# A change to a kernel

A Trainium2 kernel in raw Bass. Each change is traced through the code before it is run; then its result is given, and at the end why.

## The inputs

From the reference program:

~~~python
D_MODEL = 1024
BATCH = 1
SEQ = 1024
DEPTH = 1
DEC_BATCH = 8
DEC_SEQ = 4
PAST_LEN = 4096
PAGE_SIZE = 128
NSA_HEADS = 8
NSA_KV_HEADS = 2
NSA_GROUP = NSA_HEADS // NSA_KV_HEADS
HEAD_DIM = 64
CMP_BLOCK = 32
CMP_STRIDE = 16
CMP_HIDDEN = 2 * HEAD_DIM
SEL_BLOCK = 64
N_SEL = 16
WINDOW = 512
Q_BLOCK = 128
ROPE_THETA = 10000.0
HGRN_HEADS = 4
HGRN_DK = 128
HGRN_DV = 128
HGRN_CHUNK = 64
N_GROUPS = 4
EXPERTS_PER_GROUP = 8
N_EXPERTS = N_GROUPS * EXPERTS_PER_GROUP
TOP_K_EXPERTS = 2
D_EXPERT = 512
MOE_BLOCK = 128
NSA_WIDTH = NSA_HEADS * HEAD_DIM
KV_WIDTH = 2 * NSA_KV_HEADS * HEAD_DIM
HGRN_KW = HGRN_HEADS * HGRN_DK
HGRN_VW = HGRN_HEADS * HGRN_DV
IN_SPLITS = (NSA_WIDTH, KV_WIDTH, KV_WIDTH, KV_WIDTH, 3 * NSA_HEADS, HGRN_KW, HGRN_KW, HGRN_VW, HGRN_VW, D_MODEL, D_MODEL)
IN_WIDTH = sum(IN_SPLITS)
NORM_EPS = 1e-6
NEG = -1e9
BIG = 1e9
kernel_name = "nsa_hgrn2_hmoe_hybrid_step"
~~~

The reference program's inputs, by name, type and shape:

~~~text
x_prompt: float32 [1, 1024, 1024]
x_sample: float32 [8, 4, 1024]
cache_cmp_kv: float32 [1, 320, 128, 2, 2, 64]
cache_slc_kv: float32 [1, 320, 128, 2, 2, 64]
cache_win_kv: float32 [1, 8, 512, 2, 2, 64]
state_hgrn: float32 [1, 8, 4, 128, 128]
page_table: int32 [8, 32]
norm1: float32 [1, 1024]
w_in: float32 [1, 1024, 5400]
cmp_pe: float32 [1, 2, 32, 64]
cmp_w1: float32 [1, 2, 2048, 128]
cmp_b1: float32 [1, 2, 128]
cmp_w2: float32 [1, 2, 128, 64]
cmp_b2: float32 [1, 2, 64]
hgrn_lb_logits: float32 [2, 512]
hgrn_gnorm: float32 [1, 128]
w_proj_a: float32 [1, 512, 1024]
w_proj_b: float32 [1, 512, 1024]
w_out: float32 [1, 1024, 1024]
norm2: float32 [1, 1024]
w_router_group: float32 [1, 1024, 4]
b_router_group: float32 [1, 4]
w_router_expert: float32 [1, 4, 1024, 8]
b_router_expert: float32 [1, 4, 8]
w_exp_gate: float32 [1, 32, 1024, 512]
w_exp_up: float32 [1, 32, 1024, 512]
w_exp_down: float32 [1, 32, 512, 1024]
final_norm: float32 [1024]
~~~

## The kernel

This version passes the check below. Parts that the changes do not touch are left out, as marked.

~~~python
import math
from contextlib import ExitStack
import numpy as np
import concourse.bass as bass
from concourse import mybir
from concourse.alu_op_type import AluOpType as ALU
ACT = mybir.ActivationFunctionType
AX = mybir.AxisListType
F32 = mybir.dt.float32
I32 = mybir.dt.int32
U32 = mybir.dt.uint32
F32R = mybir.dt.float32r
P = 128
# ... lines 14 to 16 left out
NSEQ, NNEW = 8, 4
# ... lines 18 to 21 left out
HD = 64
HEADS, KVH, GRP = 8, 2, 4
KVW = 2 * KVH * HD
# ... lines 25 to 30 left out
CHW = CSTR * KVW
# ... lines 32 to 41 left out
NEG = -1e9
# ... lines 43 to 53 left out
class Kernel:
    def __init__(self, nc, ctx):
# ... lines 56 to 58 left out
        with ExitStack() as places:
            for name, words in (("ks", SEQ), ("kw", SEQ), ("qr", 2 * 4 * P)):
                for part in ("high", "low"):
                    self.attended[name, part] = places.enter_context(
                        nc.sbuf_tensor(f"{name}_{part}", [P, words], F32R))
# ... lines 64 to 77 left out
        for n, (start, tensors) in enumerate(layouts):
            with ExitStack() as places:
                if start:
                    places.enter_context(nc.sbuf_tensor(f"below{n}", [P, start], F32))
# ... lines 82 to 84 left out
        with ExitStack() as places:
            for slot in slots:
                self.expert["raw", slot] = places.enter_context(
                    nc.sbuf_tensor("e_raw%d%d" % slot, [P, KD * DE], F32))
        with ExitStack() as places:
            for slot in slots:
                self.expert["low", slot] = places.enter_context(
                    nc.sbuf_tensor("e_low%d%d" % slot, [P, KD * DE], F32R))
            for name, words in (("high0", KD * DE), ("high1", KD * DE), ("high2", KD * DE), ("x_high", 2 * D),
                                ("x_low", 2 * D), ("hid_high", 2 * DE), ("hid_low", 2 * DE)):
                self.expert[name] = places.enter_context(nc.sbuf_tensor(f"e_{name}", [P, words], F32R))
        self.arena = ctx.enter_context(nc.sbuf_tensor("arena", [P, self.words], F32))
        self.ps = ctx.enter_context(nc.psum_tensor("ps", [P, 8, 512], F32))
        self.low, self.high = 0, self.words
# ... lines 99 to 103 left out
    def buf(self, *shape, parts=P):
        n = math.prod(shape)
        a = self.arena[0:parts, self.low:self.low + n]
        self.low += n
        assert self.low <= self.high, (self.low, self.high)
        return shaped(a, shape)
# ... lines 110 to 114 left out
    def sem(self, name):
        group = self.sems[self.stages % 2]
        if self.taken == len(group):
            group.append(self.ctx.enter_context(self.nc.semaphore(name)))
        self.taken += 1
        return group[self.taken - 1]
    def pin(self, eng):
        eng.sem_inc(self.pinned, 1)
    def own_sem(self, name):
        return self.ctx.enter_context(self.nc.semaphore(name))
# ... lines 125 to 128 left out
        self.low = self.taken = 0
        self.stages += 1
    def emit(self, block):
        over = self.ctx.enter_context(self.nc.semaphore("stage_over"))
# ... lines 133 to 160 left out
def shaped(a, shape):
    if len(shape) == 1:
        return a
    names = "abcde"[:len(shape)]
    return a.rearrange(f"p ({' '.join(names)}) -> p {' '.join(names)}", **dict(zip(names, shape)))
class Steps:
    def __init__(self, eng, sem, per=0, i=0):
        self.eng, self.sem, self.per, self.i, self.n = eng, sem, per, i, 0
# ... lines 169 to 176 left out
def bc(a, axis, n):
    u = a.unsqueeze(axis)
    shape = list(u.shape)
    shape[axis] = n
    return u.broadcast_to(shape)
# ... lines 182 to 186 left out
def norm_rows(k, d, hT, w2, ident):
    nc, ps = k.nc, k.ps
    C, N = 4, 256
    W = C // 2
    raw, high, low = w2
    k.low = NORMED
# ... lines 193 to 244 left out
        step = Steps(dve, step_sem)
# ... lines 246 to 308 left out
class Before:
    def __init__(self, banks_read, weights_split, weights_used, rows_stored):
        self.banks_read, self.weights_split = banks_read, weights_split
        self.weights_used, self.rows_stored = weights_used, rows_stored
def project(k, hT, w, out, wbuf, wsplit, z, before):
    nc = k.nc
    chunks, width = ZC // ZCH, ZCH
    N, BANKS = NT, 3
    rounds = chunks // 2
    wbuf = wbuf.rearrange("p u (c n) -> p u c n", c=KD)
    high, low = (part.rearrange("p u (c n) -> p u c n", c=KD) for part in wsplit)
# ... lines 320 to 379 left out
def recurrence_row(block):
    cuts = {}
    at = 0
# ... lines 383 to 386 left out
def columns_rotary(k, d, res, hT, wbuf, wsplit, ident, rows_out, before):
# ... lines 388 to 392 left out
    high, low = (part.rearrange("p u (c n) -> p u c n", c=KD) for part in wsplit)
    NR, H2 = HEADS + 2 * KVH, HD // 2
    k.low = KD * TPAD * 2
# ... lines 396 to 403 left out
    k.low = 2 * KD * TPAD
    gate, sg = k.buf(TH, 512), k.buf(TH, 512)
    k.low = THIRD
# ... lines 407 to 482 left out
        for src, new_p, new_s in ((d["zn"][:, 512:512 + KVW], "cmp_p", "cmp_s"), (d["slc_rows"], "slc_p", "slc_s")):
# ... lines 484 to 488 left out
    def vector(dve):
        dve.sem_inc(w_split, 2)
        def split(i, u):
            n = 2 * i + u
            dve.wait_ge(w_loaded[u], 16 * i + 16)
            dve.wait_ge(multiplied, N * (n + 1))
            nc.vector.tensor_copy(high[:, u], wbuf[:, u]).then_inc(w_high, 1)
            dve.wait_ge(w_high, n + 1)
            nc.vector.tensor_tensor(low[:, u], wbuf[:, u], high[:, u].bitcast(F32), ALU.subtract).then_inc(w_split, 1)
# ... lines 498 to 520 left out
        step = Steps(dve, prep_step)
        def differences(m):
# ... lines 523 to 537 left out
            middle, end = c3[:, :, :, SUB // 2 - 1:SUB // 2], by_group[:, :, :, HGS - 1:HGS]
# ... lines 539 to 545 left out
            step(nc.vector.tensor_tensor(own["R"].rearrange("p t (g n) -> p t g n", g=HG - 1), bc(middles, 2, HG - 1),
                                         ends[:, :, 0:HG - 1].unsqueeze(3).broadcast_to([P, TH, HG - 1, HNS]),
                                         ALU.subtract))
            nc.vector.tensor_tensor(Rl, ends[:, :, HG - 1:HG].broadcast_to([P, TH, HG]), ends, ALU.subtract)
            nc.vector.tensor_scalar(own["R"], own["R"], 0.0, None, ALU.min).then_inc(diffs_ready, 1)
# ... lines 551 to 574 left out
    def tensor(pe):
        pe.sem_inc(multiplied, 2 * N)
        before.banks_read(pe)
        def chunk(i, u, thirds=range(N)):
# ... lines 579 to 587 left out
        flat = ro.rearrange("p h n -> p (h n)")
# ... lines 589 to 633 left out
            nc.scalar.activation(res["qT"][:, :, tile(i)], ps[:, 6].rearrange("p (j n) -> p j n", j=4), ACT.Copy)
            nc.scalar.activation(res["qrT"][:, :, tile(i)], ps[:, 7].rearrange("p (j n) -> p j n", j=4), ACT.Copy
                                 ).then_inc(act_copied, 1)
# ... lines 637 to 693 left out
def projections_stage(k, d, res, ident, rows_out, top):
# ... lines 695 to 697 left out
    w1, w1_high, w1_low = (shaped(places[name][:, :], (2, KD * ZCH)) for name in ("w1_raw", "w1_high", "w1_low"))
    wc, wc_high, wc_low = (shaped(places[name][:, :], (2, KD * P)) for name in ("wc_raw", "wc_high", "wc_low"))
    attention, k.high = k.high, top
    first, after_first = norm_rows(k, d, hT, w2, ident)
    k.low = NORMED
# ... lines 703 to 713 left out
class Compress:
    def __init__(self, k, d, name, halves, chunks, ident, ckT, cv, c0):
        self.k, self.d, self.ident, self.ckT, self.cv = k, d, ident, ckT, cv
        self.halves, self.chunks, self.n = halves, chunks, halves * chunks
        self.w1, self.w2 = k.buf(2, 16, P), k.buf(2, HD)
        self.b1, self.pe = k.buf(2), k.buf(2, 16)
        self.b2k, self.b2v, self.c0 = k.buf(1), k.buf(P), c0
        self.xT = k.buf(2, 8, KVH * self.n)
        self.x, self.t, self.hid = (k.buf(KVH * self.n) for _ in range(3))
        s = lambda what: k.sem(f"{name}_{what}")
        self.params_loaded, self.chunks_transposed = s("params_loaded"), s("chunks_transposed")
        self.act_copied, self.dve_copied, self.hid_summed = s("act_copied"), s("dve_copied"), s("hid_summed")
        self.cubed, self.sigmoid_ready, self.hid_ready = s("cubed"), s("sigmoid_ready"), s("hid_ready")
        self.kv_summed, self.ckv_ready, self.step = s("kv_summed"), s("ckv_ready"), s("c_step")
        self.c0_summed, self.c0_ready = s("c0_summed"), s("c0_ready")
    def sync_start(self, sp):
        d = self.d
        for to, src in ((self.w1, d["cmp_w1"].rearrange("p (c j n) -> p c j n", c=2, j=16)),
                        (self.w2, d["cmp_w2"].rearrange("p (c n) -> p c n", c=2)), (self.b1, d["cmp_b1"]),
                        (self.pe, d["pe"].rearrange("p (c j) -> p c j", c=2)), (self.b2k, d["cmp_b2k"]),
                        (self.b2v, d["cmp_b2v"].partition_broadcast(P).rearrange("p o n -> p (o n)"))):
# ... lines 735 to 758 left out
        for s2 in range(8):
# ... lines 760 to 768 left out
    def hidden(self, pe, it, c, parts=(0, 1)):
# ... lines 770 to 782 left out
    def keys_values(self, pe, it, c):
# ... lines 784 to 787 left out
        for h in range(KVH):
# ... lines 789 to 791 left out
            else:
                for b in range(self.halves):
                    rows = min(P, n - 1 - b * P)
# ... lines 795 to 800 left out
        for s2 in pieces:
# ... lines 802 to 814 left out
        step = Steps(dve, self.step, 6 + self.halves, it)
        step.n = 3 * c
# ... lines 817 to 827 left out
    def biases(self, dve, it):
        nc, ps, n = self.k.nc, self.k.ps, self.n
        step = Steps(dve, self.step, 6 + self.halves, it)
        step.n = 6
        dve.wait_ge(self.kv_summed, it * 2 + 2 + 1)
        step(nc.vector.tensor_scalar(self.ckT[:, 0:n - 1], ps[:, 6, 0:n - 1], self.b2k, None, ALU.add))
        for b in range(self.halves):
            rows = min(P, n - 1 - b * P)
# ... lines 836 to 841 left out
def prompt_compress_stage(k, d, res, ident, c0):
# ... lines 843 to 866 left out
    def vector(dve):
        comp.dve_start(dve)
        for c in range(2):
            comp.copies(dve, 0, c, range(1, 8, 2))
            comp.cube(dve, 0, c)
# ... lines 872 to 878 stand in the diff
    A = k.attended
    part = lambda name: [A[name, p][:, :] for p in ("high", "low")]
    ks, kw = part("ks"), part("kw")
    qr = [shaped(p, (2, 4, P)) for p in part("qr")]
    identR, masks, mc = A["ident"][:, :], shaped(A["masks"][:, :], (2, P)), shaped(A["mc"][:, :], (QT, P))
    pick, bd = shaped(A["pick"][:, :], (3, P)), shaped(A["bd"][:, :], (2, 4, P))
    k.low = ATTENDED
# ... lines 886 to 892 left out
    sem = lambda what: k.sem(f"p_{what}")
# ... lines 894 to 962 left out
    def sync(sp):
# ... lines 964 to 968 left out
        sp.dma_start(gates, d["zn"].rearrange("(t p) c -> p t c", p=P)[:, :, ZC - 24:ZC]).then_inc(consts_loaded, 16)
# ... lines 970 to 975 stand in the diff
                sp.dma_start(d["oaT"].rearrange("(a g n) t -> a n g t", a=KVH, g=GRP)[kv, :, :, i * P:(i + 1) * P],
                             x[kv * HD:(kv + 1) * HD, i % 2].rearrange("p (g n) -> p g n", g=GRP)
# ... lines 978 to 981 left out
    def add(eng, op, name, s):
# ... lines 983 to 985 left out
        to = acc[:, i % 2, br]
# ... lines 987 to 990 left out
        if first == last:
            op.tensor_copy(to, prob[:, s % NP]).then_inc(summed[name], 1)
        elif s == first + 1:
            op.tensor_tensor(to, prob[:, (s - 1) % NP], prob[:, s % NP], ALU.add).then_inc(summed[name], 2)
        elif s > first:
            eng.wait_ge(summed[name], summed_by[s] - 1)
# ... lines 997 to 1002 stand in the diff
            if adder[s] == "pool":
                add(pool, nc.gpsimd, "pool", s)
    def tensor(pe):
# ... lines 1006 to 1011 left out
        def bank_free(n):
            if n >= PAIRS:
                before = units[n - PAIRS]
                if before[0] == "score":
                    pe.wait_ge(probs_ready, score_number[before] + 1)
                else:
                    pe.wait_ge(units_read, other_number[before] + 1)
            return 2 * (n % PAIRS)
# ... lines 1020 to 1038 left out
                        nc.tensor.matmul(out, res["qT"][r, g, i * P:(i + 1) * P], res["ckT"][r, 0:w],
                                         start=(g == 0), stop=False)
# ... lines 1041 to 1051 left out
        def score(n, i, br, b):
# ... lines 1053 to 1059 left out
            rows = [slice(kv * HD, (kv + 1) * HD) for kv in range(KVH)]
# ... lines 1061 to 1152 left out
    def vector(dve):
        step = Steps(dve, step_sem)
# ... lines 1155 to 1162 left out
        for b in range(3):
            nc.vector.tensor_reduce(rows_of[:, 2, b:b + 1], row[:, :, b * GRP:(b + 1) * GRP], AX.XY, ALU.add)
            for kv in range(KVH):
                at = kv * HD + b * GRP
# ... lines 1167 to 1182 left out
            nc.vector.tensor_tensor(qr[1][:, i % 2], res["qrT"][:, :, i * P:(i + 1) * P], qr[0][:, i % 2].bitcast(F32),
                                    ALU.subtract).then_inc(q_low, 1)
# ... lines 1185 to 1193 left out
        def edge(n, i, br, b, place):
# ... lines 1195 to 1197 left out
            to = by_head(nm[:, i % 2])[:, :, 0:GRP] if br == CMP else parts[:, br - 1, place]
# ... lines 1199 to 1206 left out
        def diagonal(to, bank, sign):
            rows = bc(ps[:, bank, 0:P], 1, 4)
# ... lines 1209 to 1214 left out
        def finish(n, i, part):
# ... lines 1216 to 1219 left out
            elif part == 1:
                for kv in range(KVH):
                    to = scale[:, kv * HD:kv * HD + 3 * GRP].rearrange("p (b g) -> p b g", b=3)
# ... lines 1223 to 1226 left out
                for kv in range(KVH):
                    to = scale[:, kv * HD:kv * HD + 3 * GRP].rearrange("p (b g) -> p b g", b=3)
# ... lines 1229 to 1234 left out
            else:
# ... lines 1236 to 1242 left out
                dve.sem_inc(units_read, 1)
# ... lines 1244 to 1254 left out
        nc.vector.tensor_tensor(ks[1], res["ksT"][:, 0:SEQ], ks[0].bitcast(F32), ALU.subtract).then_inc(keys_low, 1)
# ... lines 1256 to 1259 left out
        for n, unit in enumerate(units):
# ... lines 1261 to 1265 left out
            while waiting and (waiting[0][0] + 2 <= n or unit == ("finish", QT - 1, 0)):
                add(dve, nc.vector, "dve", waiting.pop(0)[1])
# ... lines 1268 to 1274 stand in the diff
    UNIT, LEAD, NX, HALF = 8, 3, 5, CHW // 2
    PIECES = 2 * UNIT
# ... lines 1277 to 1293 stand in the diff
    fold, spread = k.buf(R), k.buf(P)[0:R]
    mx, mask, pm, row, nb = k.buf(NBLK), k.buf(NBLK - 1), k.buf(2), k.buf(P)[0:2], k.buf(2)
    rowmax, out, st = k.buf(R)[0:2], k.buf(2 * P + 3), k.buf(8)[0:R]
# ... lines 1297 to 1305 stand in the diff
    x_turned, x_high, x_low, x_used = sem("x_turned"), sem("x_high"), sem("x_low"), sem("x_used")
    hid_summed, cubed, tanh_ready, hid_ready = sem("hid_summed"), sem("cubed"), sem("tanh_ready"), sem("hid_ready")
    kv_summed, ckT_ready, cv_ready, q_ready = sem("kv_summed"), sem("ckT_ready"), sem("cv_ready"), sem("q_ready")
# ... lines 1309 to 1314 left out
    mask_ready, mask_spread, pm_ready, pm_turned = sem("mask_ready"), sem("mask_spread"), sem("pm_ready"), sem("pm_turned")
# ... lines 1316 to 1322 stand in the diff
    HID, SCORE, VALUE, SMALL = 4, 6, ps[:, 7, 0:256], ps[:, 7, 256:512]
    turns = [("x", j) for j in range(LEAD)]
    for b in range(NSEQ + 1):
        for n in range(PIECES):
# ... lines 1327 to 1330 left out
            if n >= 7 and b < NSEQ:
                turns.append(("keys", b, n - 7))
# ... lines 1333 to 1339 stand in the diff
        sp.wait_ge(masks_reset, 1)
        for j in range(J):
            sp.dma_start(wmask[j * R:(j + 1) * R, NNEW:NNEW + P], d["smask"][:, j * P:(j + 1) * P]).then_inc(consts_loaded, 16)
        for at in (0, NNEW + P):
            sp.dma_start(wmask[0:R, at:at + NNEW], d["smask"][:, WINDOW:]).then_inc(consts_loaded, 16)
        for to, src in ((cover, d["cover"].rearrange("p (b n) -> p b n", b=2)), (same, d["same"]),
                        (forced, d["forced"].rearrange("p (b n) -> p b n", b=2))):
            sp.dma_start(to, src).then_inc(consts_loaded, 16)
        def small(b):
            sp.dma_start(xw, d["cache_win"][b].rearrange("(p s) c -> p s c", s=4)).then_inc(small_loaded, 16)
            sp.dma_start(vnew, d["slc_rows"][new(b), P:KVW]).then_inc(small_loaded, 16)
            sp.dma_start(wnew, d["win_rows"][new(b), P:KVW]).then_inc(small_loaded, 16)
        small(0)
        for b in range(NSEQ):
# ... lines 1354 to 1357 left out
            for br in range(3):
                for h in range(KVH):
                    sp.dma_start(d["branches"][br, new(b), h * 256:(h + 1) * 256].rearrange("t (g n) -> g t n", g=GRP),
                                 o[h * 16:(h + 1) * 16, b % 2, br, h * HD:(h + 1) * HD]).then_inc(stored[b % 2], 16)
# ... lines 1362 to 1392 stand in the diff
            pool.wait_ge(pm_ready, b + 1)
            for half in range(2):
# ... lines 1395 to 1403 stand in the diff
            if b >= 2:
# ... lines 1405 to 1407 left out
            cmp_rows(b, 1)
            add_mask(b - 1)
        add_mask(NSEQ - 1)
    def tensor(pe):
        def bank_free(*item):
            if place[item] >= 4:
                kind, *of_what = turns[place[item] - 4]
                if kind == "x":
                    pe.wait_ge(x_low, of_what[0] + 1)
                elif kind == "keys":
                    pe.wait_ge(keys_copied, 9 * of_what[0] + of_what[1] + 1)
                elif of_what[1] < 2:
                    pe.wait_ge(act_pT, 2 * of_what[0] + of_what[1] + 1)
                else:
                    pe.wait_ge(dve_pT, of_what[0] + 1)
            return bank(*item)
        def turn(j):
            b, c, s2 = of(j)
            if s2 == 0:
                pe.wait_ge(xc_loaded[c], 32 * b + 32)
            to = ps[:, bank_free("x", j)].rearrange("p (n h) -> p h n", h=KVH)
# ... lines 1429 to 1440 stand in the diff
            for part in range(2):
                n = KVH * (CN - part)
                ins = split_matmul(nc, ps[:, HID + c, 0:n], [a[c][:, part * UNIT + s2] for a in w1],
                                   [a[:, j % NX, KVH * part:KVH * part + n] for a in (xh, xl)],
                                   start=(s2 + part == 0), stop=(s2 + part == UNIT))
            ins.then_inc(x_used, 1)
            if s2 == UNIT - 1:
                pe.wait_ge(x_used, j + 1)
                pe.sem_inc(hid_summed, 1)
        def keys_values(b, c):
# ... lines 1451 to 1453 left out
            if c == 1:
                pe.wait_ge(out_copied, b)
                pe.wait_ge(mask_read, b + 1)
            for h in range(KVH):
# ... lines 1458 to 1460 left out
                else:
                    for half in range(2):
                        rows = min(P, SCMP - half * P)
# ... lines 1464 to 1466 left out
        def quarters(b, lo, keys):
            for j in range(J):
                ins = nc.tensor.matmul(ps[j * R:(j + 1) * R, SCORE, lo:lo + keys(j).shape[1]], qr[:, b], keys(j),
                                       start=True, stop=True)
            return ins
        def turn_keys(b, g):
            if g == 0:
# ... lines 1474 to 1480 stand in the diff
                ins = nc.tensor.transpose(ps[:, to, m * P:(m + 1) * P], keys, ident)
            ins.then_inc(keys_turned, 1)
        def key_scores(b, half):
# ... lines 1484 to 1488 left out
            quarters(b, 0, lambda j: kT[:, (4 * half + j) * 512:(4 * half + j + 1) * 512]).then_inc(scores_ready, 1)
        def window_scores(b):
# ... lines 1491 to 1495 left out
            quarters(b, NNEW + P, lambda j: stash["kwT"][:, mine]).then_inc(scores_ready, 1)
        def scores_of_blocks(b):
            pe.wait_ge(ckT_ready, b + 1)
            if b == 0:
                pe.wait_ge(q_ready, 1)
            nc.tensor.matmul(SMALL[0:R, 0:SCMP], q[:, b], ckT[:, 0:SCMP], start=True, stop=True).then_inc(cmp_scores, 1)
        def turn_cmp_probs(b):
            pe.wait_ge(cmp_probs, b + 1)
            nc.tensor.transpose(SMALL[:, 0:R], p[:, 0:P], ident[0:R, 0:R])
            nc.tensor.transpose(SMALL[0:SCMP - P, R:2 * R], p[:, P:SCMP], ident[0:R, 0:R]).then_inc(cmp_turned, 1)
# ... lines 1506 to 1512 left out
        def same_heads(b):
            pe.wait_ge(imp_ready, b + 1)
            nc.tensor.matmul(SMALL[0:R, 0:NBLK], same, imp, start=True, stop=True).then_inc(same_summed, 1)
        def spread_mask(b):
            if b == 0:
                pe.wait_ge(folds_ready, 1)
# ... lines 1519 to 1535 left out
        def turn_probs(b):
            for half in range(2):
                pe.wait_ge(probs_ready, 3 * b + 2 + half)
                to = bank_free("probs", b, half)
                for m in range(4):
                    n = half * 4 + m
                    ins = nc.tensor.transpose(ps[:, to, m * P:(m + 1) * P], s[:, n * P:(n + 1) * P], ident)
                ins.then_inc(probs_turned, 1)
            to = bank_free("probs", b, 2)
            nc.tensor.transpose(ps[:, to, 0:P], s[:, SELW:SELW + P], ident)
            nc.tensor.transpose(ps[0:NNEW, to, P:2 * P], s[:, 2 * 512:SELW], ident)
            nc.tensor.transpose(ps[0:NNEW, to, 2 * P:3 * P], s[:, SELW + P:ALLW], ident).then_inc(probs_turned, 1)
# ... lines 1548 to 1554 stand in the diff
                    nc.tensor.matmul(VALUE[j * R:(j + 1) * R, 0:P], pT[:, n, j * R:(j + 1) * R], xs[:, n // 4, at:at + P],
                                     start=(n == 0), stop=(n == 7 and j > 0))
            nc.tensor.matmul(VALUE[0:R, 0:P], pnT[:, 0, 0:R], vnew, start=False, stop=True)
            for j in range(J):
                nc.tensor.matmul(VALUE[j * R:(j + 1) * R, P:2 * P], pwT[:, j * R:(j + 1) * R], xw[:, j, P:KVW],
                                 start=True, stop=(j > 0))
            nc.tensor.matmul(VALUE[0:R, P:2 * P], pnT[:, 1, 0:R], wnew, start=False, stop=True).then_inc(pv_summed, 1)
        def fold_out(b):
            pe.wait_ge(out_copied, b + 1)
            pe.wait_ge(cmp_out_read, b + 1)
            nc.tensor.matmul(ps[0:R, SCORE, 0:2 * P + 3], fold, out, start=True, stop=True).then_inc(folded, 1)
        for j in range(LEAD):
            turn(j)
        for b in range(NSEQ + 1):
            for n in range(PIECES):
# ... lines 1570 to 1604 left out
                        same_heads(b)
                        key_scores(b, 1)
# ... lines 1607 to 1613 stand in the diff
            act.wait_ge(x_turned, j + 1)
            if j >= NX:
# ... lines 1616 to 1620 left out
        def copy_keys(b, g):
            if g == 0:
                act.wait_ge(scores_ready, 3 * b)
                act.wait_ge(w1_split, 2)
# ... lines 1625 to 1647 left out
                                     ).then_inc(act_pT, 1)
        def copy_out(b):
# ... lines 1650 to 1657 stand in the diff
                if b < NSEQ and j + LEAD < NSEQ * PIECES:
                    copy_high(j + LEAD)
# ... lines 1660 to 1675 left out
                        copy_scores(b, 1)
                if b and n == 9:
# ... lines 1678 to 1700 stand in the diff
                dve.wait_ge(x_used, j - NX + 1)
            nc.vector.tensor_tensor(xl[:, j % NX], ps[:, bank("x", j)], xh[:, j % NX].bitcast(F32), ALU.subtract
                                    ).then_inc(x_low, 1)
        def cube(b, c):
# ... lines 1705 to 1707 left out
            step(nc.vector.tensor_scalar(x, ps[:, HID + c], c0[:, c:c + 1], None, ALU.add))
# ... lines 1709 to 1721 left out
        def values_of_blocks(b):
            dve.wait_ge(kv_summed, 2 * b + 2)
            dve.wait_ge(cmp_out_summed, b)
            for half in range(2):
                rows = min(P, SCMP - half * P)
# ... lines 1727 to 1730 left out
        def window(b):
# ... lines 1732 to 1735 left out
            nc.vector.tensor_tensor(s[:, 2 * 512:ALLW], ps[:, SCORE, 0:P + 2 * NNEW], wmask, ALU.add).then_inc(win_read, 1)
# ... lines 1737 to 1770 left out
        def maxima(b):
            dve.wait_ge(mask_spread, b + 1)
            nc.vector.tensor_copy(mask, SMALL[:, 0:NBLK - 1]).then_inc(mask_read, 1)
            dve.wait_ge(mask_read, b + 1)
            step(nc.vector.tensor_tensor(mx[:, 0:NBLK - 1], mx[:, 0:NBLK - 1], mask, ALU.add))
            nc.vector.tensor_reduce(pm[:, 0:1], mx, AX.X, ALU.max).then_inc(pm_ready, 1)
# ... lines 1777 to 1784 left out
        def copy_cmp_out(b):
# ... lines 1786 to 1788 left out
            nc.vector.tensor_copy(o[:, b % 2, 0], ps[0:R, SCORE, 0:P]).then_inc(cmp_out_read, 1)
# ... lines 1790 to 1793 left out
        def final(b):
            dve.wait_ge(folded, b + 1)
            step(nc.vector.tensor_copy(st[:, 3:6], ps[0:R, SCORE, 2 * P:2 * P + 3]))
# ... lines 1797 to 1799 left out
            for br in (1, 2):
# ... lines 1801 to 1806 stand in the diff
            for n in range(PIECES):
# ... lines 1808 to 1813 stand in the diff
                        window(b - 1)
# ... lines 1815 to 1849 left out
class Lower:
    def __init__(self, k, d, name):
        self.k, self.d = k, d
        self.logits, self.lb, self.lbc = k.buf(2, HH), k.buf(HH), k.buf(HH)
        self.loaded, self.exp, self.diff = (k.sem(f"{name}_lb_{w}") for w in ("loaded", "exp", "step"))
# ... lines 1855 to 1866 left out
def hgrn_prompt_stage(k, d, ident):
    nc, ps = k.nc, k.ps
    rows = [k.buf(HH, HROW) for _ in range(QT)]
# ... lines 1870 to 1872 left out
    S, osq, tri, ss = k.buf(HH, P), k.buf(HH, P), k.buf(P), k.buf(2, 3, HH)
    sem = lambda what: k.sem(f"hp_{what}")
# ... lines 1875 to 1880 left out
    flat = lambda a: a.rearrange("p h n -> p (h n)")
# ... lines 1882 to 1928 left out
    def tensor(pe):
        def inside(i):
# ... lines 1931 to 1936 left out
            for h in range(HH):
# ... lines 1938 to 1945 left out
                for a in range(2):
                    for g in range(HG):
                        at = g * HGS + a * SUB
# ... lines 1949 to 2022 left out
def merge_stage(k, d, ident, route):
# ... lines 2024 to 2026 left out
    N = NSMP
# ... lines 2028 to 2031 left out
    g8, e8, top, idx, idf = k.buf(8), k.buf(8), k.buf(2, 8), k.buf(2, 8), k.buf(2, 8)
# ... lines 2033 to 2037 left out
    k.low = base
    x, x2, h2, sq, h2T = k.buf(D), k.buf(D), k.buf(D), k.buf(D), k.buf(KD, P)
    mg = k.buf(2, KD, P)
    k.low = base = base + 2 * 4 * D
    wo = k.buf(KD, D)
    k.low = base
# ... lines 2044 to 2049 left out
    S = k.buf(HH, NSEQ, DK)
    reset, tri, seqmask, gn = k.buf(HH * N), k.buf(N)[0:N], k.buf(NSEQ)[0:N], k.buf(DK)[0:N]
    ss, gcol = k.buf(3, HH)[0:N], k.buf(N)
    flat = lambda a: a.rearrange("p h n -> p (h n)")
    rows = slice(SEQ, SEQ + N)
    sem = lambda what: k.sem(f"m_{what}")
# ... lines 2056 to 2068 left out
    sem = lambda what: k.sem(f"hs_{what}")
# ... lines 2070 to 2150 left out
        for to, src in ((flat(v), d["zh"][rows, 0:512]), (flat(hg), d["zh"][rows, 512:1024])):
            act.dma_start(to, src).then_inc(v_loaded, 16)
        for to, src in ((reset, d["reset4"]), (tri, d["blocktri"]), (seqmask, d["seqmask"])):
# ... lines 2154 to 2182 left out
        nc.scalar.activation(flat(kh), flat(qh), ACT.Exp, scale=-1.0).then_inc(exps, 1)
# ... lines 2184 to 2190 left out
        for to, src in ((wr, d["w_router"].rearrange("p (c n) -> p c n", c=KD)),
                        (br_, d["b_router"].partition_broadcast(P).rearrange("p o n -> p (o n)")),
                        (g2, d["norm2"].partition_broadcast(P).rearrange("p o n -> p (o n)")),
                        (iota, d["iota"][:, 0:NE])):
# ... lines 2195 to 2326 left out
        for half in range(2):
# ... lines 2328 to 2337 left out
    def vector(dve):
# ... lines 2339 to 2342 left out
        step = Steps(dve, step_sem)
        merging = Steps(dve, merge_step)
        def keys():
# ... lines 2346 to 2408 left out
        def merge(n):
# ... lines 2410 to 2412 left out
            for s in range(2):
                at = g * W3 if g < 2 else 0
# ... lines 2415 to 2500 left out
    iota, valid, before, ones = k.buf(NE), k.buf(NT), k.buf(P), k.buf(P)
    hot, a, rank = k.buf(2, NT, NE), k.buf(NT, NE), k.buf(NT, NE)
    tmp, r, lim = k.buf(2, NT, NE), k.buf(2, NT), k.buf(EPG)
    more, upto, start, one = k.buf(NE), k.buf(NE), k.buf(NE), k.buf(NE)
# ... lines 2505 to 2513 left out
        for to, src in ((iota, d["iota"][:, 0:NE]), (valid, d["valid"]), (before, d["before"]), (lim, d["limits"]),
                        (tbl, d["block_ids"]), (token, d["token_ids"])):
# ... lines 2516 to 2530 left out
        flat = a.rearrange("p t e -> p (t e)")
# ... lines 2532 to 2534 left out
        step = Steps(dve, step_sem)
# ... lines 2536 to 2593 left out
        step(nc.vector.scalar_tensor_tensor(out=r, in0=rb, scalar=-float(P), in1=r, op0=ALU.mult, op1=ALU.add))
        step(nc.vector.scalar_tensor_tensor(out=alt, in0=blk, scalar=float(P), in1=r, op0=ALU.mult, op1=ALU.add))
        step(nc.vector.scalar_tensor_tensor(out=scat, in0=r, scalar=float(NB + 1), in1=blk, op0=ALU.mult,
                                            op1=ALU.add))
# ... lines 2598 to 2603 left out
def experts_stage(k, d, ident, blocks):
    nc, ps = k.nc, k.ps
    FJ = DE // P
    HALF = KD * DE // 2
    raw, low = ([[k.expert[part, (m, u)][:, :] for u in range(2)] for m in range(3)] for part in ("raw", "low"))
# ... lines 2609 to 2611 left out
    k.low = SPLIT
    x, y, sg, hid = k.buf(2, D), k.buf(2, D), k.buf(2, DE), k.buf(2, DE)
    src, index = k.buf(NB + 1), k.buf(2)
# ... lines 2615 to 2650 left out
        def step(eng, before, block, after):
            if after:
                load(GATE, *after)
                load(UP, *after)
            load(DOWN, *block)
# ... lines 2656 to 2716 left out
        def step(eng, before, block, after):
            gate(*block)
            turn_hid(*before)
            up(*block)
            if after:
                turn(*after)
            down(*before)
# ... lines 2724 to 2763 left out
        def step(eng, before, block, after):
            sigmoid(*block)
            copy_hid(*before)
            if after:
                weight_high(GATE, *after)
                copy_x(*after)
                weight_high(UP, *after)
            store(*before)
            weight_high(DOWN, *block)
# ... lines 2773 to 2818 left out
        def step(eng, before, block, after):
            gated(*block)
            split_hid(*before)
            if after:
                weight_low(GATE, *after)
            hidden(*block)
            if after:
                split_x(*after)
                weight_low(UP, *after)
            weight_low(DOWN, *block)
# ... lines 2829 to 2832 left out
def combine_stage(k, d, route, gather, rows_out):
# ... lines 2834 to 2838 left out
    rows = [k.own_sem(f"f_rows_loaded{n}") for n in range(3)]
    step_sem, summed, squared, rooted, y_ready, stored = (
        k.sem(f"f_{w}") for w in ("step", "summed", "squared", "rooted", "y_ready", "stored"))
# ... lines 2842 to 2865 left out
    def vector(dve):
        step = Steps(dve, step_sem)
        def total(t):
            if t % G == 0:
                dve.wait_ge(x_loaded[t // G], 16)
                dve.wait_ge(rows[t // G], 32 * G)
# ... lines 2872 to 2885 left out
def build(nc, d, upto=99):
    with ExitStack() as ctx:
# ... lines 2888 to 2890 left out
        ident = k.keep(P)
        rows_out = ctx.enter_context(nc.semaphore("kv_rows_stored"))
        route, gather, blocks = k.keep(NT, 4), k.keep(2, NT), k.keep(NB + 2)
        stash = {"qT": k.keep(4, NSMP), "qrT": k.keep(4, NSMP), "ksT": k.keep(NSMP), "kwT": k.keep(NSMP)}
        c0 = k.keep(2)
        top = k.high
# ... lines 2897 to 2908 stand in the diff
            lambda: experts_stage(k, d, ident, blocks),
# ... lines 2910 to 2915 left out
def release(k, high):
    k.high = high
# ... lines 2918 to 2926 left out
def shape_constants(np):
# ... lines 2928 to 2933 left out
    for b in range(QT):
# ... lines 2935 to 2938 left out
        end = np.arange(PCMP)[None] * CSTR + CBLK - 1
# ... lines 2940 to 2950 left out
    same = ((r[:, None] % NNEW == r[None] % NNEW) & (r[:, None] // 16 == r[None] // 16)).astype(f)
# ... lines 2952 to 3031 left out
~~~

## The check

Each version is built for the chip and then run in the instruction-level simulator with its race detector on. The run must end, and the outputs must be finite and agree with the reference within bounds. A version can fail by a data race, a semaphore race, a deadlock, NaN or inf, wrong values, a read of memory that it has not written, or a refusal by the build. The simulator fills memory that was never written with NaN and refuses most reads of bytes that still belong to an earlier tile.

## Change 1, to the kernel above

~~~diff
--- before.py
+++ after.py
@@ -872,7 +872,46 @@
             comp.gelu(dve, 0, c)
         comp.biases(dve, 0)
     k.stage(sync=sync, tensor=tensor, scalar=scalar, vector=vector)
-def prompt_stage(k, d, res, stash, ident):
+class Ahead:
+    def __init__(self, k, end):
+        at = 28672
+        self.kT = k.arena[:, at:at + KVH * 16 * P]
+        at += KVH * 16 * P
+        self.xc = shaped(k.arena[:, at:at + CHW], (2, CHW // 2))
+        at += CHW
+        self.pages, self.lane = k.arena[:, at:at + 2 * NSEQ], k.arena[:, at + 2 * NSEQ:at + 2 * NSEQ + 1]
+        at += 2 * NSEQ + 1
+        self.chunk_f, self.chunk = (shaped(k.arena[:, at + m * 6 * NSEQ:at + (m + 1) * 6 * NSEQ], (3, 2 * NSEQ)) for m in (0, 1))
+        self.over = at + 12 * NSEQ
+        assert self.over <= end
+        self.w1_raw = self.kT.rearrange("p (c j n) -> p c j n", c=2, j=16)
+        self.w1_loaded, self.pages_loaded = k.own_sem("s_w1_loaded"), k.own_sem("s_pages_loaded")
+        self.chunk_ready, self.xc_loaded = k.own_sem("s_chunk_ready"), [k.own_sem(f"s_xc_loaded{u}") for u in range(2)]
+    def load_weights(self, sp, d):
+        sp.dma_start(self.w1_raw, d["cmp_w1"].rearrange("p (c j n) -> p c j n", c=2, j=16)).then_inc(self.w1_loaded, 16)
+    def rows(self, nc, d, to, b, c):
+        for half in range(2):
+            at = 2 * b + half
+            nc.gpsimd.indirect_dma_start(
+                to[:, half], None, d["cache_cmp"].rearrange("r (c n) -> (r c) n", c=2),
+                bass.IndirectOffsetOnAxis(ap=self.chunk[:, c, at:at + 1].bitcast(I32), axis=0)).then_inc(self.xc_loaded[c], 16)
+    def number_rows(self, nc, pool, d):
+        pages, lane, chunk_f, ready = self.pages, self.lane, self.chunk_f, self.chunk_ready
+        pool.dma_start(pages.bitcast(I32), d["pages"]).then_inc(self.pages_loaded, 16)
+        pool.dma_start(lane, d["lane8"]).then_inc(self.pages_loaded, 16)
+        pool.wait_ge(self.pages_loaded, 32)
+        nc.gpsimd.tensor_copy(chunk_f[:, 2], pages.bitcast(I32)).then_inc(ready, 1)
+        pool.wait_ge(ready, 1)
+        nc.gpsimd.tensor_scalar(chunk_f[:, 2], chunk_f[:, 2], 8.0, lane, ALU.mult, ALU.add).then_inc(ready, 1)
+        pool.wait_ge(ready, 2)
+        for c in range(2):
+            ins = nc.gpsimd.tensor_scalar(chunk_f[:, c], chunk_f[:, 2], 2.0, float(c), ALU.mult, ALU.add)
+        ins.then_inc(ready, 1)
+        pool.wait_ge(ready, 3)
+        whole = lambda a: a.rearrange("p a n -> p (a n)")
+        nc.gpsimd.tensor_copy(whole(self.chunk).bitcast(I32), whole(chunk_f)).then_inc(ready, 1)
+        pool.wait_ge(ready, 4)
+def prompt_stage(k, d, res, stash, ident, ahead):
     assert SEQ // SBLK == NSEL
     nc, ps = k.nc, k.ps
     CMP, SEL, WIN = range(3)
@@ -970,6 +1009,7 @@
         sp.wait_ge(zeroed, 1)
         with sp.Fori(NE, NB) as b:
             sp.dma_start(d["yb"][tile(b), :], zero).then_inc(cleared, 16)
+        ahead.load_weights(sp, d)
         for i in range(QT):
             sp.wait_ge(x_ready, i + 1)
             for kv in range(KVH):
@@ -997,6 +1037,8 @@
             op.tensor_tensor(to, to, prob[:, s % NP], ALU.add).then_inc(summed[name], 1)
     def gpsimd(pool):
         nc.gpsimd.memset(zero, 0.0).then_inc(zeroed, 1)
+        ahead.number_rows(nc, pool, d)
+        ahead.rows(nc, d, ahead.xc, 0, 0)
         for name, first in (("qT", SEQ), ("qrT", SEQ), ("ksT", SEQ), ("kwT", SEQ + WINDOW)):
             nc.gpsimd.tensor_copy(stash[name], res[name][..., first:first + NSMP])
         for s in range(len(scores)):
@@ -1268,7 +1310,7 @@
             if unit[0] != "score":
                 {"full": full, "edge": edge, "turn": turn, "finish": finish}[unit[0]](n, *unit[1:])
     k.stage(sync=sync, tensor=tensor, scalar=scalar, vector=vector, gpsimd=gpsimd)
-def sample_stage(k, d, stash, ident, c0):
+def sample_stage(k, d, stash, ident, c0, ahead):
     nc, ps = k.nc, k.ps
     R, CN, J = KVH * GRP * NNEW, 2 * P, 4
     SELW, ALLW = 2 * 512 + NNEW, 2 * 512 + P + 2 * NNEW
@@ -1277,17 +1319,18 @@
     w1 = [[shaped(k.sampled[f"w1_{part}{c}"][:, :], (16, P)) for c in range(2)] for part in ("high", "low")]
     xh, xl = (shaped(k.sampled[f"x_{part}"][:, :], (NX, 512)) for part in ("high", "low"))
     k.low = SAMPLED
-    kT = k.buf(KVH * 16 * P)
-    w1_raw = kT.rearrange("p (c j n) -> p c j n", c=2, j=16)
-    xc, xs_pair, xw = k.buf(2, 2, HALF), k.buf(2, 2, CHW), k.buf(4, KVW)
+    kT, w1_raw = ahead.kT, ahead.w1_raw
+    xc, xs_even = [ahead.xc, k.buf(2, HALF)], k.buf(2, CHW)
     w2, b2k, b2v = k.buf(2, HD), k.buf(1), k.buf(P)
     x, t, hid = (k.buf(KVH * CN) for _ in range(3))
     ckT, cv = k.buf(CN), k.buf(2 * P)
+    k.low = ahead.over
+    xs_pair, xw = [xs_even, k.buf(2, CHW)], k.buf(4, KVW)
     s, pT, pwT, pnT = k.buf(ALLW), k.buf(8, P), k.buf(P), k.buf(2, P)[0:NNEW]
     wT, wmask = k.buf(WINDOW), k.buf(P + 2 * NNEW)
     q, qr = k.buf(NSEQ, R), k.buf(NSEQ, R)
     vnew, wnew = k.buf(P)[0:NNEW], k.buf(P)[0:NNEW]
-    pages, lane, chunk_f, chunk = k.buf(NSEQ * 2), k.buf(1), k.buf(3, NSEQ * 2), k.buf(3, NSEQ * 2)
+    chunk = ahead.chunk
     p, pcT = k.buf(CN)[0:R], k.buf(2, R)
     cover, same, forced = k.buf(2, NBLK), k.buf(R)[0:R], k.buf(2, NBLK)[0:R]
     imp, score, top = k.buf(NBLK)[0:R], k.buf(3, NBLK)[0:R], k.buf(2, 8)[0:R]
@@ -1297,9 +1340,8 @@
     o = k.buf(2, 3, P)[0:R]
     sem = lambda what: k.sem(f"s_{what}")
     params_loaded, consts_loaded, masks_reset = sem("params_loaded"), sem("consts_loaded"), sem("masks_reset")
-    w1_loaded, w1_high, w1_split = sem("w1_loaded"), sem("w1_high"), sem("w1_split")
-    chunk_ready, pages_loaded = sem("chunk_ready"), k.own_sem("s_pages_loaded")
-    xc_loaded = [k.own_sem(f"s_xc_loaded{u}") for u in range(2)]
+    w1_loaded, w1_high, w1_split = ahead.w1_loaded, sem("w1_high"), sem("w1_split")
+    xc_loaded = ahead.xc_loaded
     xs_loaded = [k.own_sem(f"s_xs_loaded{u}") for u in range(2)]
     small_loaded, dve_step = sem("small_loaded"), sem("step")
     stored = [sem(f"stored{u}") for u in (0, 1)]
@@ -1316,7 +1358,7 @@
     row_ready, row_turned, nb_ready, masked = sem("row_ready"), sem("row_turned"), sem("nb_ready"), sem("masked")
     probs_ready, probs_turned, act_pT, dve_pT = sem("probs_ready"), sem("probs_turned"), sem("act_pT"), sem("dve_pT")
     pv_summed, out_copied, folded, out_ready = sem("pv_summed"), sem("out_copied"), sem("folded"), sem("out_ready")
-    folds_ready, mask_read = sem("folds_ready"), sem("mask_read")
+    folds_ready, mask_read, q_zeroed = sem("folds_ready"), sem("mask_read"), sem("q_zeroed")
     flat = lambda a: a.rearrange("p a n -> p (a n)")
     new = lambda b: bass.ds(b * NNEW + SEQ, NNEW)
     of = lambda j: (j // PIECES, j // UNIT % 2, j % UNIT)
@@ -1333,7 +1375,6 @@
     place = {item: n for n, item in enumerate(turns)}
     bank = lambda *item: place[item] % 4
     def sync(sp):
-        sp.dma_start(w1_raw, d["cmp_w1"].rearrange("p (c j n) -> p c j n", c=2, j=16)).then_inc(w1_loaded, 16)
         for to, src in ((w2, d["cmp_w2"].rearrange("p (c n) -> p c n", c=2)), (b2k, d["cmp_b2k"]),
                         (b2v, d["cmp_b2v"].partition_broadcast(P).rearrange("p o n -> p (o n)"))):
             sp.dma_start(to, src).then_inc(params_loaded, 16)
@@ -1362,31 +1403,13 @@
         for u in (0, 1):
             sp.wait_ge(stored[u], 96 * (NSEQ // 2))
     def gpsimd(pool):
-        pool.dma_start(pages.bitcast(I32), d["pages"]).then_inc(pages_loaded, 16)
-        pool.dma_start(lane, d["lane8"]).then_inc(pages_loaded, 16)
-        nc.gpsimd.memset(wmask, NEG).then_inc(masks_reset, 1)
-        pool.wait_ge(pages_loaded, 32)
-        nc.gpsimd.tensor_copy(chunk_f[:, 2], pages.bitcast(I32)).then_inc(chunk_ready, 1)
-        pool.wait_ge(chunk_ready, 1)
-        nc.gpsimd.tensor_scalar(chunk_f[:, 2], chunk_f[:, 2], 8.0, lane, ALU.mult, ALU.add).then_inc(chunk_ready, 1)
-        pool.wait_ge(chunk_ready, 2)
-        for c in range(2):
-            ins = nc.gpsimd.tensor_scalar(chunk_f[:, c], chunk_f[:, 2], 2.0, float(c), ALU.mult, ALU.add)
-        ins.then_inc(chunk_ready, 1)
-        pool.wait_ge(chunk_ready, 3)
-        nc.gpsimd.tensor_copy(flat(chunk).bitcast(I32), flat(chunk_f)).then_inc(chunk_ready, 1)
-        pool.wait_ge(chunk_ready, 4)
         def cmp_rows(b, c):
-            for half in range(2):
-                at = 2 * b + half
-                nc.gpsimd.indirect_dma_start(
-                    xc[:, c, half], None, d["cache_cmp"].rearrange("r (c n) -> (r c) n", c=2),
-                    bass.IndirectOffsetOnAxis(ap=chunk[:, c, at:at + 1].bitcast(I32), axis=0)).then_inc(xc_loaded[c], 16)
+            ahead.rows(nc, d, xc[c], b, c)
         def slc_rows(b):
             for half in range(2):
                 at = 2 * b + half
                 nc.gpsimd.indirect_dma_start(
-                    xs_pair[:, b % 2, half], None, d["cache_slc"],
+                    xs_pair[b % 2][:, half], None, d["cache_slc"],
                     bass.IndirectOffsetOnAxis(ap=chunk[:, 2, at:at + 1].bitcast(I32), axis=0)
                 ).then_inc(xs_loaded[b % 2], 16)
         def add_mask(b):
@@ -1395,9 +1418,20 @@
                 a = s[:, half * 512:(half + 1) * 512].rearrange("p (m a c) -> p m a c", m=4, c=4)
                 block = bc(bc(mask[:, half * 32:(half + 1) * 32], 2, 4), 1, 4)
                 nc.gpsimd.tensor_tensor(a, a, block, ALU.add).then_inc(masked, 1)
-        cmp_rows(0, 0)
         cmp_rows(0, 1)
         slc_rows(0)
+        nc.gpsimd.memset(wmask, NEG).then_inc(masks_reset, 1)
+        nc.gpsimd.memset(q, 0.0)
+        nc.gpsimd.memset(qr, 0.0).then_inc(q_zeroed, 1)
+        pool.wait_ge(q_zeroed, 1)
+        for to, src in ((q, stash["qT"]), (qr, stash["qrT"])):
+            for h in range(KVH):
+                r = slice(h * HD, (h + 1) * HD)
+                for g in range(GRP):
+                    at = h * GRP * NNEW + g * NNEW
+                    ins = nc.gpsimd.tensor_copy(to[r, :, at:at + NNEW],
+                                                src[r, g, :].rearrange("p (b t) -> p b t", t=NNEW))
+        ins.then_inc(q_ready, 1)
         for b in range(1, NSEQ):
             pool.wait_ge(x_turned, PIECES * (b - 1) + UNIT)
             cmp_rows(b, 0)
@@ -1429,12 +1463,12 @@
             for h in range(KVH):
                 for half in range(2):
                     at = (h * CSTR + 2 * s2) * HD
-                    ins = nc.tensor.transpose(to[:, h, half * P:(half + 1) * P], xc[:, c, half, at:at + P], ident)
+                    ins = nc.tensor.transpose(to[:, h, half * P:(half + 1) * P], xc[c][:, half, at:at + P], ident)
             ins.then_inc(x_turned, 1)
         def hidden(j):
             b, c, s2 = of(j)
-            if j == 0:
-                pe.wait_ge(w1_split, 2)
+            if b == 0 and s2 == 0:
+                pe.wait_ge(w1_split, c + 1)
             pe.wait_ge(x_low, j + 1)
             if s2 == 0 and b:
                 pe.wait_ge(cubed, 2 * b + c - 1)
@@ -1474,7 +1508,7 @@
                 pe.wait_ge(xs_loaded[b % 2], 32 * (b // 2) + 32)
             if g == 8:
                 pe.wait_ge(small_loaded, 48 * b + 48)
-            xs, to = xs_pair[:, b % 2], bank_free("keys", b, g)
+            xs, to = xs_pair[b % 2], bank_free("keys", b, g)
             for m in range(4):
                 n = 4 * g + m
                 keys = xw[:, m, 0:P] if g == 8 else xs[:, n // CSTR, n % CSTR * KVW:n % CSTR * KVW + P]
@@ -1548,7 +1582,7 @@
         def values(b):
             pe.wait_ge(act_pT, 2 * b + 2)
             pe.wait_ge(dve_pT, b + 1)
-            xs = xs_pair[:, b % 2]
+            xs = xs_pair[b % 2]
             for n in range(8):
                 for j in range(J):
                     at = (4 * j + n % 4) * KVW + P
@@ -1607,7 +1641,7 @@
                 if b and n == 9:
                     values(b - 1)
     def scalar(act):
-        for c in range(2):
+        def weights_high(c):
             act.wait_ge(w1_loaded, 16)
             nc.scalar.activation(w1[0][c], w1_raw[:, c], ACT.Copy).then_inc(w1_high, 1)
         def copy_high(j):
@@ -1650,8 +1684,10 @@
             act.wait_ge(pv_summed, b + 1)
             act.wait_ge(probs_ready, 3 * b + 3)
             nc.scalar.activation(out[:, 0:2 * P], VALUE, ACT.Copy).then_inc(out_copied, 1)
+        weights_high(0)
         for j in range(LEAD):
             copy_high(j)
+        weights_high(1)
         for b in range(NSEQ + 1):
             for n in range(PIECES):
                 j = PIECES * b + n
@@ -1678,23 +1714,14 @@
                     copy_out(b - 1)
     def vector(dve):
         step = Steps(dve, dve_step)
-        for c in range(2):
+        def split(c):
             dve.wait_ge(w1_high, c + 1)
             nc.vector.tensor_tensor(w1[1][c], w1_raw[:, c], w1[0][c].bitcast(F32), ALU.subtract
                                     ).then_inc(w1_split, 1)
-        nc.vector.memset(q, 0.0)
-        nc.vector.memset(qr, 0.0)
-        nc.vector.tensor_reduce(fold, ident.rearrange("p (j r) -> p r j", j=J), AX.X, ALU.add)
-        step(nc.vector.tensor_copy(spread.rearrange("p (j r) -> p j r", j=J), bc(ident[0:R, 0:R], 1, J)))
-        dve.sem_inc(folds_ready, 1)
-        for to, src in ((q, stash["qT"]), (qr, stash["qrT"])):
-            for h in range(KVH):
-                r = slice(h * HD, (h + 1) * HD)
-                for g in range(GRP):
-                    at = h * GRP * NNEW + g * NNEW
-                    ins = nc.vector.tensor_copy(to[r, :, at:at + NNEW],
-                                                src[r, g, :].rearrange("p (b t) -> p b t", t=NNEW))
-        ins.then_inc(q_ready, 1)
+        def folds():
+            nc.vector.tensor_reduce(fold, ident.rearrange("p (j r) -> p r j", j=J), AX.X, ALU.add)
+            step(nc.vector.tensor_copy(spread.rearrange("p (j r) -> p j r", j=J), bc(ident[0:R, 0:R], 1, J)))
+            dve.sem_inc(folds_ready, 1)
         def copy_low(j):
             dve.wait_ge(x_high, j + 1)
             if j >= NX:
@@ -1801,6 +1828,7 @@
                 ins = nc.vector.tensor_scalar(o[:, b % 2, br], ps[0:R, SCORE, (br - 1) * P:br * P], st[:, 5 + br:6 + br],
                                               None, ALU.mult)
             ins.then_inc(out_ready, 1)
+        split(0)
         for j in range(LEAD):
             copy_low(j)
         for b in range(NSEQ + 1):
@@ -1808,6 +1836,10 @@
                 j = PIECES * b + n
                 if b < NSEQ and j + LEAD < NSEQ * PIECES:
                     copy_low(j + LEAD)
+                if j == 1:
+                    split(1)
+                if j == 4:
+                    folds()
                 if b:
                     if n == 0:
                         cube(b - 1, 1)
@@ -2897,12 +2929,13 @@
         res = {"qT": k.keep(4, TPAD), "qrT": k.keep(4, TPAD), "ksT": k.keep(TPAD), "kwT": k.keep(WINDOW + TPAD),
                "vs": k.keep(NT, P), "vw": k.keep(NT + WINDOW // P, P), "ckT": k.keep(P), "cv": k.keep(P)}
         attention = k.high
+        ahead = Ahead(k, attention)
         k.high = top
         stages = [
             lambda: (release(k, attention), projections_stage(k, d, res, ident, rows_out, top)),
             lambda: prompt_compress_stage(k, d, res, ident, c0),
-            lambda: prompt_stage(k, d, res, stash, ident),
-            lambda: (release(k, top), sample_stage(k, d, stash, ident, c0)),
+            lambda: prompt_stage(k, d, res, stash, ident, ahead),
+            lambda: (release(k, top), sample_stage(k, d, stash, ident, c0, ahead)),
             lambda: hgrn_prompt_stage(k, d, ident),
             lambda: merge_stage(k, d, ident, route),
             lambda: dispatch_stage(k, d, route, gather, blocks),
~~~

### Trace

1. Hunks in order.
   - New class `Ahead` fixes arena words from 28672: `kT`/`w1_raw`, `xc` (c = 0 half), `pages`, `lane`, `chunk_f`, `chunk`. It owns `w1_loaded`, `pages_loaded`, `chunk_ready`, `xc_loaded[0..1]`.
   - `prompt_stage`: SP issues the `cmp_w1` load. Pool numbers the rows and gathers (b, c) = (0, 0).
   - `sample_stage` buffers: `xc` becomes a list, `xs_pair` a list of two, the allocator jumps to `ahead.over`, and `chunk` comes from `ahead`.
   - Semaphores: `w1_loaded` and `xc_loaded` come from `ahead`; `q_zeroed` is new.
   - SP loses the w1 load. Pool loses the numbering and gather (0,0), and gains the zeroing and filling of `q`, `qr`.
   - PE indexes the lists and waits `w1_split` as `c + 1`.
   - ACT and DVE interleave the two weight halves with the first x blocks; DVE defers `folds`.
   - `build` creates `ahead` after `attention` is taken.

2. `Ahead` layout. `KVH * 16 * P` is 4096, so `kT` is 28672..32768. `CHW = CSTR * KVW` is 16 * 256 = 4096, so `xc` is 32768..36864, shaped (2, 2048). `pages` has 16 words and `lane` one, to 36881. `6 * NSEQ` = 48 = 3 * 16, so `chunk_f` and `chunk` end at 36977 = `over`. None overlaps another. `kT` split as (2, 16, 128) matches the old view.

3. Does the lower half of the sample stage run into 28672? From `SAMPLED`: `xc[1]` 4096, `xs_even` 8192, `w2` 128, `b2k` 1, `b2v` 128, three buffers of 512 = 1536, `ckT` 256, `cv` 256: total 14593. The named parts below `SAMPLED` are four w1 pieces of 2048 and two x pieces of 5 * 512, together 13312. The sum is 27905, 767 words below 28672. The value of `SAMPLED` is left out; it must be at most 14079, and 13312 satisfies that.

4. Does the upper half fit? From 36977: `xs` odd 8192, `xw` 1024, `s` 1160, `pT` 1024, `pwT` 128, `pnT` 256, `wT` 512, `wmask` 136, `q` and `qr` 512, `vnew` and `wnew` 256, `p` 256, `pcT` 64, `same` 32, `top` 16, `fold` 32, `spread` 128, `pm` 2, `row` 128, `nb` 2, `rowmax` 32, `out` 259, `st` 8, `o` 768. That is 14927. With NBLK = 65 the remaining buffers (`cover`, `forced`, `imp`, `score`, `mx`, `mask`) add 649, giving 15576. The end is 52553 words, 210212 bytes. The old layout ended at 51786, so growth is only the 767-word gap.

5. The limit. The Trainium skill's SBUF page gives about 208 KiB usable, 212992 bytes or 53248 words. Kept buffers take ident 128, route 36, gather 18, stash 320, c0 2 and about 51 for blocks, near 555, leaving `top` near 52693. That leaves about 140 words, if the arena has that whole size, which is left out. `attention` lies about 15104 words lower (9216 + 1152 + 1664 + 1152 + 1664 + 256), near 37589, so `over <= end` holds under the same assumption.

6. Does the prompt stage itself use words above 28672? It allocates from `ATTENDED`, whose split parts total about 8960 words, leaving about 19700 words. Its buffer lines 886 to 892 are left out, and its allocator only asserts against `k.high`. This cannot be closed from the printed lines; no printed line shows an overlap.

7. Pool in the prompt stage. `pages_loaded` gets 16 + 16 and is waited at 32, so both loads have landed. The cast increments `ready` to 1, the scale to 2, the last of two c writes to 3, the integer cast to 4; each is waited before the next reader. The c = 0 write carries no increment and relies on the c = 1 write after it. Each Q7 core takes the same partitions in both and in the cast, so no core reads another core's bytes. The removed block's waits all moved with it. The offsets of the gather are complete at `ready` 4.

8. Gather counts. `ahead.rows(..., 0, 0)` adds 32 to `xc_loaded[0]` in the prompt stage. In the sample stage `cmp_rows(0, 1)` adds 32 to `xc_loaded[1]`. PE waits `32 * b + 32`, the full count of both halves. For b = 1 Pool waits `x_turned` 8, when transposes 0..7 have read `xc[0]`; then the count reaches 64. For b = 7 it waits 104 and the count reaches 256. These semaphores are owned, so no later stage takes them from a group. A gather still in flight across the stage change is covered by the PE wait.

9. Weights. `w1_loaded` reaches 16 by one DMA and ACT waits 16. ACT: `weights_high(0)`, `copy_high(0..2)`, `weights_high(1)`, then the loop. DVE: `split(0)` on `w1_high` 1, `copy_low(0..2)`; at j = 0 `copy_low(3)`; at j = 1 `copy_low(4)`, then `split(1)` on `w1_high` 2. Can this circle? `weights_high(1)` needs only turns 0..2, which PE issues before its loop. `copy_low(3)` and `(4)` are below `NX` = 5 and need no `x_used`. `hidden(0)` needs `w1_split` 1, from `split(0)`. `hidden(8)` needs 2, and DVE gives that at j = 1, so no cycle.

10. Does `kT` overwrite `w1_raw` too soon? `copy_keys` at g = 0 waits `w1_split` 2, after DVE's last read; ACT's own reads come earlier in its queue and each DVE split waited on them. This holds.

11. `xs_pair[b % 2][:, half]` and `xc[c][:, half, at:at + P]` name the same shapes as before. The odd `xs` buffer is 8192 words at `over`; both are written by gathers before `xs_loaded` is waited. Every printed user was changed.

12. `q` and `qr` on Pool. Two memsets, the second increments `q_zeroed`; the wait precedes the copies. Each core zeroes and then fills its own partitions in order. The copies at `r` = 0..63 and 64..127 keep partitions and dtype, SBUF to SBUF, legal for GpSimd. `stash` was written by Pool one stage earlier. Sixteen copies, the last increments `q_ready` to 1. GpSimd completion needs all eight cores, and no later instruction completes before its own queue predecessors on a core.

13. Who reads `q` and `qr`? `scores_of_blocks(0)` waits `q_ready` 1. `quarters` reads `qr`. Formerly DVE wrote it ahead of every `x_low`, which also ordered PE; now only `q_ready` does. Could `key_scores(0, 0)` come first on PE? The key turns start at n = 7, so key 3 arrives at n = 10. `keys_values(b, 1)` waits `mask_read` b + 1, and the mask derives from the block scores, so c = 0 alone (finished at j = 7) feeds `ckT` and `scores_of_blocks`. `same_heads(b)`, which needs those scores, stands before `key_scores(b, 1)`. The exact slot of `key_scores(b, 0)` is left out; an early block score is the natural reading.

14. `folds` at j = 4. `spread_mask(0)` waits `folds_ready` 1, and `step` waits for the copy before the increment; `fold_out` comes later on PE. DVE at j = 4 needs x 7, so `x_used` 3, from hidden 0..2, which do not need `folds`. `masks_reset` now follows gathers that Pool issues without waiting, so SP's wait is met.

15. Weighing. Counts, bounds and orders close on printed lines. The riskiest new access is the prompt-stage writing of 28672..36977, whose separation rests on unseen buffer sizes; next is the 140-word margin. In the sample stage the reuse closes on `act.wait_ge(w1_split, 2)` and `pe.wait_ge(xc_loaded[c], 32 * b + 32)`. A pass is the forecast; an overlap in the prompt stage, seen as a race, is the main alternative.

Verdict before the run: it passes the check (chance of passing: 77 in 100).

### Result

The version failed with a data race.

~~~text
RaceCondition: Serialization hazard (Pool instruction with Q7 core 4 reading SBUF partitions 64-79 then Pool instruction with Q7 core 0 reading SBUF partitions 64-79): the earlier instruction completes at semaphore $106 >= 32 and engine Pool has only waited for $106 >= 0 when the current instruction issues; two Q7 cores both reading, or both writing, the same 16 SBUF partitions at the same time can corrupt data and hang the Pool engine (seen on trn2 hardware). Make the Pool engine wait for the earlier instruction's completion before it issues the current one.
Earlier instruction:
I-15213 :  PL DMACopy out=[dt.float32@arena_set+15360:[[53120, 128], [1, 2048]]] in=[dt.float32@in_cache_cmp_set:[[2048, 5120], [1, 2048]], dt.int32@arena_set+36946:[[53120, 128], [1, 1]], R[Pool_last_index_15211]] queue=qPoolDynamic mode=Copy oob_is_err=True cce_op=AluOpType.bypass single_packet=False ant_dge_precooked=False  update:S[s_xc_loaded1]+=16
Current instruction:
I-15228 :  PL TensorCopy out=[dt.float32@arena_set+3449105:[[53120, 64], [32, 8], [1, 4]]] in=[dt.float32@arena_set+3452439:[[53120, 64], [1, 32]]] 
~~~

## Trying a fix

The earlier instruction, I-15213, is the second gather of `cmp_rows(0, 1)`: offset word 36946 is `chunk` base 36929 plus 16 + 1, and 32 is its count on `s_xc_loaded1`. Core 4 reads its offsets on partitions 64-79. The current one, I-15228, is the first `h = 1` copy into `q`. Pool counts cores from the operand's start partition, 64, so core 0 reads those partitions. The change moved these copies from DVE to Pool behind unawaited gathers.

Every offset gather must complete before the `h = 1` copies, and the copies before the next gather. `cmp_rows(1, 0)` waits only `x_turned`, so it has the same slip. Filling `q` and `qr` first, between waits on `xc_loaded[0]` and `q_ready`, closes both sides without waiting for the new gathers.

~~~diff
--- before.py
+++ after.py
@@ -1419,7 +1419,5 @@
                 block = bc(bc(mask[:, half * 32:(half + 1) * 32], 2, 4), 1, 4)
                 nc.gpsimd.tensor_tensor(a, a, block, ALU.add).then_inc(masked, 1)
-        cmp_rows(0, 1)
-        slc_rows(0)
-        nc.gpsimd.memset(wmask, NEG).then_inc(masks_reset, 1)
+        pool.wait_ge(xc_loaded[0], 32)
         nc.gpsimd.memset(q, 0.0)
         nc.gpsimd.memset(qr, 0.0).then_inc(q_zeroed, 1)
@@ -1433,4 +1431,8 @@
                                                 src[r, g, :].rearrange("p (b t) -> p b t", t=NNEW))
         ins.then_inc(q_ready, 1)
+        pool.wait_ge(q_ready, 1)
+        nc.gpsimd.memset(wmask, NEG).then_inc(masks_reset, 1)
+        cmp_rows(0, 1)
+        slc_rows(0)
         for b in range(1, NSEQ):
             pool.wait_ge(x_turned, PIECES * (b - 1) + UNIT)
~~~

At the copies only the prompt stage's gather could be open, and 32 on `xc_loaded[0]` is its two halves; the next increment there follows that wait. `q_ready` at 1 ends all copies before any full-width Pool work. Pool waits on nothing that needs its own later gathers, so no cycle appears. No buffer moves. The remaining risk is a fault hidden so far, likely PE's first read of `qr` or the new buffer placement; a pass is favoured. Chance of passing: 80 in 100.

The patched version passed the check.

The pass confirms that the reported hazard is gone in the simulator; the patched version was not run on a chip. The patch cures the fault. It gives up part of the overlap: `cmp_rows(0, 1)` and `slc_rows(0)` now issue after the fill of `q` and `qr`. No run tested the wait on `xc_loaded[0]` or the move of the `wmask` memset alone. Whether the stage change already ends the prompt stage's gather stands on lines left out. "before any full-width Pool work" means later work: both query memsets precede the copies.

## Why change 1 failed

The message states the deciding rule: two Q7 cores may not both read, or both write, the same 16 SBUF partitions at the same time, so Pool must wait between such instructions. The `h == 0` copies start at partition 0, so their cores match the gather's. Before the change VectorE, which has no Q7 cores, made these copies. A run on a trn2 chip would be at risk too: corruption or a hang is possible there.

The trace in hindsight. Step 12 went wrong: "Each core zeroes and then fills its own partitions in order." It assumed the 16k map for the operands that `r = slice(h * HD, (h + 1) * HD)` starts at 64.

Of the earlier Pool instructions in its stage, step 12 set only the memsets against the copies. It never set the copies beside `cmp_rows(0, 1)` and `slc_rows(0)`, which step 14 itself calls "gathers that Pool issues without waiting". The offset read on all 128 partitions is printed in `rows`.

Step 7's conclusion survives, because every operand there starts at partition 0. Step 8's "covered by the PE wait" holds only for the gathered data: a wait on PE does not hold Pool's own copies behind that gather.

Step 5's margin of about 140 words rests on an arena size that the message does not bear out, and step 15 repeats it without the condition. The message gives an arena row of 53120 words and `stash["qT"]` at 52759. If keeps run downward without gaps, `top` is likely 52565, so 12 words remain above 52553, not about 140. Step 15 is wrong that the orders close on printed lines: the order between Pool's gather and the copies does not, and it was the deciding fault. Its bounds do not close there either, since steps 3, 5 and 6 name sizes that are left out. The overlap feared in steps 6 and 15 was not reported in either run, and the patched version moves no buffer. The trace named no definite second fault.

To carry over. When a compute instruction on GpSimd has an operand that does not start at partition 0, number the Q7 cores from each operand's start partition. Compare it with every earlier Pool instruction not yet waited for, including indirect gathers whose offset operands span all partitions, and with every later Pool instruction that issues before its own completion is waited for. A wait or an explicit drain is needed where two different cores both read, or both write, the same 16 partitions.
